# A change to a kernel

A Trainium2 kernel in raw Bass. Each change is traced through the code before it is run; then its result is given, and at the end why.

## The inputs

From the reference program:

~~~python
D_MODEL = 1024
BATCH = 1
SEQ = 1024
DEPTH = 1
DEC_BATCH = 8
DEC_SEQ = 8
PAST_LEN = 1024
PAGE_SIZE = 128
D_RNN = D_MODEL
N_RNN_BLOCKS = 8
RNN_BLOCK = D_RNN // N_RNN_BLOCKS
CONV_W = 4
RG_C = 8.0
N_HEADS = 8
HEAD_DIM = 64
KV_DIM = 2 * HEAD_DIM
D_ATTN = N_HEADS * KV_DIM
D_FF = 3 * D_MODEL
FFN_CONV_W = 3
N_BUCKETS = 32
MAX_DISTANCE = 128
Q_BLOCK = 128
EPS = 1e-6
D_IN = D_RNN + 3 * D_ATTN + 2 * D_MODEL
kernel_name = 'hawk_diffattn_gated_merge_convffn_step'
~~~

The reference program's inputs, by name, type and shape:

~~~text
x_prompt: float32 [1, 1024, 1024]
x_sample: float32 [8, 8, 1024]
cache_k: float32 [1, 80, 128, 8, 128]
cache_v: float32 [1, 80, 128, 8, 128]
page_table: int32 [8, 8]
state_rglru_h: float32 [1, 8, 1024]
state_rglru_conv: float32 [1, 8, 3, 1024]
state_ffn_conv: float32 [1, 8, 2, 6144]
w_in: float32 [1, 1024, 6144]
conv_w: float32 [1, 4, 1024]
conv_b: float32 [1, 1024]
rg_w_a: float32 [1, 8, 128, 128]
rg_b_a: float32 [1, 1024]
rg_w_x: float32 [1, 8, 128, 128]
rg_b_x: float32 [1, 1024]
rg_a_param: float32 [1, 1024]
lambda_q1: float32 [1, 64]
lambda_k1: float32 [1, 64]
lambda_q2: float32 [1, 64]
lambda_k2: float32 [1, 64]
subln_g: float32 [1, 128]
rel_bias: float32 [32, 8]
w_out: float32 [1, 1024, 1024]
norm_attn: float32 [1, 1024]
norm_ffn: float32 [1, 1024]
w_up: float32 [1, 1024, 6144]
ffn_conv_w: float32 [1, 3, 6144]
ffn_conv_b: float32 [1, 6144]
w_down: float32 [1, 3072, 1024]
norm_final: float32 [1024]
~~~

## The kernel

This version passes the check below. Parts that the changes do not touch are left out, as marked.

~~~python
import math
from contextlib import ExitStack, contextmanager
import numpy as np
import concourse.bass as bass
from concourse import mybir
F32 = mybir.dt.float32
F32R = mybir.dt.float32r
I32 = mybir.dt.int32
ALU = mybir.AluOpType
ACT = mybir.ActivationFunctionType
D = 1024
SEQ = 1024
DEC_B, DEC_T = 8, 8
# ... lines 14 to 19 left out
CONV_W = 4
DFF = 3 * D
# ... lines 22 to 29 left out
PROMPT_OF = [384, 384, 256]
# ... lines 31 to 55 left out
def flat(ap):
    names = " ".join(f"d{i}" for i in range(len(ap.shape) - 1))
    return ap.rearrange(f"{names} n -> ({names}) n")
# ... lines 59 to 62 left out
    return bass.AP(tensor=ap.tensor, offset=ap.offset, ap=[[0, parts], [1, n]])
def norm_tiles(nc, sb, sem, name, load, gain, dst_hi, dst_lo, ident, ps, NT=9):
# ... lines 65 to 86 left out
    with nc.Block() as block:
# ... lines 88 to 96 left out
        def _(act):
            act.wait_ge(eps_set, 1)
            def body(ts, sample):
# ... lines 100 to 107 left out
                for u, t in enumerate(ts):
                    for q in range(2):
                        act.wait_ge(t_done, 2 * t + q + 1 + 4)
                        act.activation(
                            dst_hi[:, 4 * q:4 * q + 4, bass.ds(128 * t, n)],
                            ps[:, 2 * u + q, :].rearrange("p (k n) -> p k n", k=4)[:, :, 0:n],
                            ACT.Copy).then_inc(hi_done, 1)
            pairs(act, body)
        @block.vector
        def _(dve):
            dve.memset(eps[:, :], EPS).then_inc(eps_set, 1)
            dve.sem_inc(xn_done, 2)
            dve.sem_inc(lo_done, 4)
# ... lines 121 to 140 left out
        def _(pe):
            pe.sem_inc(t_done, 4)
# ... lines 143 to 154 left out
def setup(nc, sb, sem, ins, c):
# ... lines 156 to 172 left out
    ps = c.ps
# ... lines 174 to 196 left out
    with nc.Block() as block:
        @block.sync
        def _(sp):
            for name in ("conv_w", "conv_b", "rg_b_a", "rg_b_x", "rg_a_param"):
                r, n = ROW[name]
                sp.dma_start(prow[r:r + n, :], flat(ins[name])).then_inc(prm_in, 16)
            r, n = ROW["h0"]
            sp.dma_start(prow[r:r + n, :], flat(ins["state_rglru_h"])).then_inc(prm_in, 16)
            r, n = ROW["conv_state"]
            sp.dma_start(prow[r:r + n, :], flat(ins["state_rglru_conv"])).then_inc(prm_in, 16)
# ... lines 207 to 211 left out
            sp.dma_start(frow[0:FCONV_W, :], flat(ins["ffn_conv_w"])).then_inc(frow_in, 16)
            sp.dma_start(frow[FCONV_W:FCONV_W + 1, :], flat(ins["ffn_conv_b"])).then_inc(frow_in, 16)
            sp.dma_start(frow[FCONV_W + 1:FROW, :], flat(ins["state_ffn_conv"])).then_inc(frow_in, 16)
# ... lines 215 to 229 left out
        def _(pool):
            pool.memset(c.ident[:, :], 0.0).then_inc(id_zero, 1)
# ... lines 232 to 267 left out
            def link(ins_):
                n[0] += 1
                ins_.then_inc(chain, 1)
                dve.wait_ge(chain, n[0])
# ... lines 272 to 321 left out
    ring, tbank = {}, {}
# ... lines 323 to 336 left out
def heads(nc, sb, sem, ins, outs, c):
    ps = c.ps
    ring = [ps[:, 0, :], ps[:, 1, :]]
    S = [ps[:, 2:4, :].rearrange("p a n -> p (a n)"), ps[:, 4:6, :].rearrange("p a n -> p (a n)")]
# ... lines 341 to 383 left out
    tmp8 = sb("tmp8", [128, DEC_B], F32)
    NST = 1 + DEC_B + (CONV_W - 1) * (1 + DEC_B)
    stc = sb("stc", [128, NST], F32)
    st_rows = sb("st_rows", [NST, 128], F32)
# ... lines 388 to 394 left out
    bias_in = sem("bias_in")
# ... lines 396 to 430 left out
    ta_done = sem("ta_done")
    m2_done = sem("m2_done")
# ... lines 433 to 438 stand in the diff
    mg_out = sem("mg_out")
    setup_done = sem("heads_fill")
# ... lines 441 to 456 left out
    with nc.Block() as block:
        @block.sync
        def _(sp):
            k_rows = outs["k_rows_prompt"].rearrange("o b (t p) h n -> p (o b t) h n", p=128)
            v_rows = outs["v_rows_prompt"].rearrange("o b (t p) h n -> p (o b t) h n", p=128)
            k_new = outs["k_rows_sample"].rearrange("o b t h n -> (o b t) h n")
            v_new = outs["v_rows_sample"].rearrange("o b t h n -> (o b t) h n")
            def load_w(f, g):
                col = 128 * f + (COL0[g % 6] + 128 * (g // 6))
                sp.dma_start(w_raw[:, g % 3, :, :], w_in[:, :, bass.ds(col, 128)]).then_inc(raw_in[g % 3], 16)
            def body(f, last):
                sp.wait_ge(ttr_done, prev(f, 16, 15))
                sp.dma_start(bias[:, :], c.bias_tiles_dram[bass.ds(f, 1), :, :]
                             .rearrange("a p n -> p (a n)")).then_inc(bias_in, 16)
                sp.wait_ge(rglo_done, prev(f, 1, 0))
                for i, name in enumerate(("rg_w_a", "rg_w_x")):
                    sp.dma_start(rg_raw[:, i, :], ins[name][0, bass.ds(f, 1), :, :]
                                 .rearrange("a p n -> p (a n)")).then_inc(rg_in, 16)
                m = 0
                for s in TURN:
                    if s[0] == "W":
# ... lines 478 to 481 left out
                    if s[0] == "TR":
# ... lines 483 to 486 left out
                        sp.dma_start(big[:, b0:b0 + nb, bass.ds(f, 1), :].rearrange("p t h n -> p t (h n)"),
                                     rows[:, m % 2, 0:nb, :]).then_inc(rows_out[m % 2], 16)
                        if s[2] == 2:
                            sp.dma_start(new[:, bass.ds(f, 1), :].rearrange("p h n -> p (h n)"),
                                         rows[0:NS, m % 2, 2, :]).then_inc(rows_out[m % 2], 16)
                        m += 1
                    if s[0] == "ST":
                        sp.wait_ge(str_done, now(f, 1, 0))
                        at = 0
                        for name, n in (("rglru_h_prompt", 1), ("rglru_h_sample", DEC_B),
                                        ("rglru_conv_prompt", 3), ("rglru_conv_sample", 3 * DEC_B)):
                            sp.dma_start(flat(outs[name])[:, bass.ds(128 * f, 128)], st_rows[at:at + n, :])\
                              .then_inc(st_out, 16)
# ... lines 500 to 504 left out
            sp.sem_inc(mg_out, 16)
            sp.sem_inc(st_out, 64)
            for u in range(2):
                sp.sem_inc(rows_out[u], 64)
# ... lines 509 to 514 left out
            sp.wait_ge(st_out, 64 * (H + 1))
# ... lines 516 to 518 left out
        def _(act):
            act.sem_inc(whi_done, 6)
            act.sem_inc(rst_done, 4)
            act.wait_ge(setup_done, 2)
            def split_w(f, g, ahead):
# ... lines 524 to 532 left out
                act.activation(w_hi[:, g % 2, :, :], w_raw[:, g % 3, :, :], ACT.Copy).then_inc(whi_done, 1)
            split_w(0, K_, False)
            def body(f, last):
                chain = [0]
                def link(ins_):
                    chain[0] += 1
                    ins_.then_inc(act_chain, 1)
                    act.wait_ge(act_chain, ACT_LINKS * f + chain[0])
                m = 0
                for s in TURN:
                    if s[0] == "W" and not (last and s[1] == K_):
                        split_w(f, s[1], s[1] == K_)
                    elif s[0] == "RW":
                        act.wait_ge(rg_in, 32 * f + 32)
                        act.wait_ge(ring_done, prev(f, NRING, RING[("G", 2, "i")]))
                        act.activation(rg_hi[:, :, :], rg_raw[:, :, :], ACT.Copy).then_inc(rghi_done, 1)
                    elif s[0] == "P":
                        g, cc = s[1:]
                        off, n = CHUNKS[cc]
                        np_ = PROMPT_OF[cc]
# ... lines 553 to 555 left out
                        if g == K_:
                            if cc == 0:
                                act.wait_ge(ttr_done, prev(f, 16, 15))
                            act.activation(k_hi[:, off:off + np_], src[:, 0:np_], ACT.Copy).then_inc(khi_done, 1)
# ... lines 560 to 562 left out
                        elif g == V_:
                            act.wait_ge(t_done, cur(f, NTB, TBANK[("TR", K_, cc + 1)] if cc < 2
                                                    else TBANK[("TR", V_, 0)]))
                            act.activation(kvf[:, (3 + cc) % 2, 0:n], src[:, 0:n], ACT.Copy).then_inc(vf_done, 1)
                            act.wait_ge(vf_done, now(f, 3, cc))
                            act.sem_inc(ring_free[e % 2], 1)
                        elif g == XR:
                            if cc == 0:
                                act.wait_ge(y_done, prev(f, 3, 2))
                                act.wait_ge(st_done, prev(f, 1, 0))
# ... lines 573 to 578 left out
                            act.activation(xe[:, base:base + np_], src[:, 0:np_], ACT.Copy).then_inc(xr_done, 1)
                            act.wait_ge(xr_done, now(f, 3, cc))
                            act.sem_inc(ring_free[e % 2], 1)
                        elif g == GA:
# ... lines 583 to 586 left out
                            act.sem_inc(ring_free[e % 2], 1)
                        elif g == GB:
                            act.activation(gb[:, off:off + n], src[:, 0:n], ACT.Sigmoid).then_inc(gb_done, 1)
                            act.wait_ge(gb_done, now(f, 3, cc))
                            act.sem_inc(ring_free[e % 2], 1)
                        if g == XR:
# ... lines 593 to 595 left out
                            act.activation(xc_hi[:, cc % 2, 0:n], xc[:, cc % 2, 0:n], ACT.Copy).then_inc(xchi_done, 1)
                    elif s[0] == "G":
                        cc = s[1]
                        off, n = CHUNKS[cc]
                        for part, dst, name in (("r", rr, "rg_b_a"), ("i", ii, "rg_b_x")):
# ... lines 601 to 607 left out
                            act.sem_inc(ring_free[e % 2], 1)
# ... lines 609 to 613 left out
                    elif s[0] == "TR":
# ... lines 615 to 621 left out
                        act.activation(rows[:, m % 2, 0:nb, :],
                                       tb[:, 0:128 * nb].rearrange("p (b n) -> p b n", b=nb),
                                       ACT.Copy).then_inc(row_done, 1)
                        if g == V_:
# ... lines 626 to 628 left out
                            act.activation(v_hi[:, b0:b0 + nb, :],
                                           tb[:, 0:128 * nb].rearrange("p (b n) -> p b n", b=nb),
                                           ACT.Copy).then_inc(vhi_done, 1)
                        else:
                            act.wait_ge(row_done, now(f, 6, m))
                            act.sem_inc(t_free, 1)
                        m += 1
                    elif s[0] == "ST":
                        act.wait_ge(t_done, cur(f, NTB, TBANK[s]))
                        act.wait_ge(st_out, 64 * f + 64)
                        act.activation(st_rows[:, :], tb[0:NST, 0:128], ACT.Copy).then_inc(str_done, 1)
                        act.wait_ge(str_done, now(f, 1, 0))
                        act.sem_inc(t_free, 1)
# ... lines 642 to 648 left out
                    elif s[0] == "TW":
# ... lines 650 to 655 left out
                        act.activation(wt_hi[:, 4 * part:4 * part + nb, 128 * (j % 2):128 * (j % 2) + 128],
                                       tb[:, 0:128 * nb].rearrange("p (b n) -> p b n", b=nb),
                                       ACT.Copy).then_inc(wthi_done, 1)
                    elif s[0] == "PV":
# ... lines 660 to 663 left out
                        act.activation(oT[:, :], ob[:, 0:256], ACT.Copy).then_inc(sq_done, 1)
# ... lines 665 to 672 left out
        def _(dve):
            dve.memset(eps[:, :], EPS).then_inc(setup_done, 1)
            dve.memset(xe[:, 0:CONV_W - 1], 0.0).then_inc(setup_done, 1)
            dve.sem_inc(wlo_done, 6)
            dve.sem_inc(rglo_done, 1)
            dve.sem_inc(t_free, NTB)
            dve.sem_inc(ttr_done, 16)
            dve.sem_inc(on_done, 4)
            dve.sem_inc(xclo_done, 3)
            dve.sem_inc(y_done, 3)
            dve.sem_inc(st_done, 1)
            for u in range(2):
                dve.sem_inc(ring_free[u], NRING // 2)
# ... lines 686 to 690 left out
            def body(f, last):
                chain = [0]
                def link(ins_):
                    chain[0] += 1
                    ins_.then_inc(dve_chain, 1)
                    dve.wait_ge(dve_chain, DVE_LINKS * f + chain[0])
                m = 0
                for s in TURN:
                    if s[0] == "W" and not (last and s[1] == K_):
                        split_w(f, s[1], s[1] == K_)
                    elif s[0] == "RW":
# ... lines 702 to 708 left out
                        dve.tensor_copy(xs[:, :, 0:CONV_W - 1], hp[:, r0:r0 + 3 * DEC_B]
                                        .rearrange("p (b t) -> p b t", b=DEC_B)).then_inc(hp_done, 1)
                    elif s[0] == "P" and s[1] in (K_, Q_):
                        g, cc = s[1:]
                        off, n = CHUNKS[cc]
                        np_ = PROMPT_OF[cc]
# ... lines 715 to 741 left out
                        dve.sem_inc(ring_free[e % 2], 1)
                    elif s[0] == "P" and s[1] == XR:
                        cc = s[2]
                        off, n = CHUNKS[cc]
                        np_ = PROMPT_OF[cc]
# ... lines 747 to 770 left out
                    elif s[0] == "G":
                        cc = s[1]
                        off, n = CHUNKS[cc]
                        np_ = PROMPT_OF[cc]
# ... lines 775 to 783 left out
                        if cc == 2:
                            a_s = aa[:, np_:n].rearrange("p (b t) -> p b t", b=DEC_B)[:, :, 0]
                            b_s = ii[:, np_:n].rearrange("p (b t) -> p b t", b=DEC_B)[:, :, 0]
                            h0 = hp[:, ROW["h0"][0]:ROW["h0"][0] + DEC_B]
# ... lines 788 to 794 left out
                        else:
                            link(dve.tensor_copy(stc[:, 0:1], yy[:, np_ - 1:np_]))
                            link(dve.tensor_copy(stc[:, 1:1 + DEC_B], yy[:, np_:n]
                                                 .rearrange("p (b t) -> p b t", b=DEC_B)[:, :, DEC_T - 1]))
                            at = 1 + DEC_B
                            link(dve.tensor_copy(stc[:, at:at + 3], xe[:, SEQ:SEQ + 3]))
                            dve.tensor_copy(stc[:, at + 3:NST].rearrange("p (b t) -> p b t", b=DEC_B),
                                            xs[:, :, DEC_T:DEC_T + 3]).then_inc(st_done, 1)
# ... lines 803 to 805 left out
                    elif s[0] == "TR" and s[1] == V_:
# ... lines 807 to 813 left out
                    elif s[0] == "QK":
# ... lines 815 to 817 left out
                        if j == 0:
                            dve.wait_ge(bias_in, 16 * f + 16)
                        dve.wait_ge(qk_done, now(f, 8, j))
                        if j == 0:
                            dve.wait_ge(t_done, prev(f, NTB, TBANK[("TW", 7, 1)]))
# ... lines 823 to 829 stand in the diff
                                                     accum_out=mx[:, i:i + 1]).then_inc(ttr_done, 1)
                        dve.wait_ge(ttr_done, cur(f, 16, 2 * j + 1))
                        dve.tensor_scalar(nmx[:, :], mx[:, :], -1.0, None, ALU.mult).then_inc(nmx_done, 1)
# ... lines 833 to 839 left out
                    elif s[0] == "TW":
# ... lines 841 to 846 left out
                    elif s[0] == "SS":
# ... lines 848 to 853 left out
                    elif s[0] == "FG":
# ... lines 855 to 859 left out
                        link(dve.tensor_copy(c.gb_new[:, bass.ds(f, 1), :].rearrange("p a n -> p (a n)"),
# ... lines 861 to 865 left out
        def _(pe):
            pe.sem_inc(ring_done, NRING)
            pe.sem_inc(t_done, NTB)
            pe.sem_inc(pv_done, 4)
            def body(f, last):
                for s in TURN:
# ... lines 872 to 883 left out
                    elif s[0] == "G":
# ... lines 885 to 896 left out
                    elif s[0] == "TR":
# ... lines 898 to 904 left out
                        for b, n, _ in blocks_of(cc):
                            last_ = pe.transpose(tb[0:n, b:b + 128], kvf[:, slot, b:b + n], c.ident[:, :])
                        last_.then_inc(t_done, 1)
# ... lines 908 to 914 stand in the diff
                        nk = 256 * (j // 2 + 1)
                        if j == 0:
# ... lines 917 to 927 left out
                    elif s[0] == "TW":
# ... lines 929 to 932 left out
                        for b in range(nb):
                            kb = 4 * part + b
                            last_ = pe.transpose(tb[:, 128 * b:128 * (b + 1)], E[0][:, 128 * kb:128 * (kb + 1)],
                                                 c.ident[:, :])
                        last_.then_inc(t_done, 1)
                    elif s[0] == "PV":
# ... lines 939 to 948 left out
                    elif s[0] == "SS":
# ... lines 950 to 959 left out
def sampled(nc, sb, sem, ins, outs, c):
    ps = c.ps
# ... lines 962 to 966 left out
    ptab = sb("ptab", [1, DEC_B * NPAGES], I32)
# ... lines 968 to 1013 left out
    pt_done = sem("pt_done")
    pthi_done = sem("pthi_done")
    ptlo_done = sem("ptlo_done")
# ... lines 1017 to 1020 left out
    sq_done = sem("s_sq_done")
    ss_done = sem("s_ss_done")
# ... lines 1023 to 1028 stand in the diff
        body(0, 0)
        body(1, 1)
        with eng.Fori(1, 3) as i:
            for u in range(2):
                body(2 * i + u, u)
        for b in range(6, DEC_B + 2):
            body(b, b % 2)
    def has(b, d):
        return not isinstance(b, int) or 0 <= b - d < DEC_B
    with nc.Block() as block:
        @block.sync
        def _(sp):
# ... lines 1041 to 1045 left out
            def page_of(b, n):
                return sp.value_load(ptab[0:1, bass.ds(NPAGES * b + n, 1)], min_val=0,
                                     max_val=ins["cache_k"].shape[1] - 1)
            def load(page, pool, dst, done):
                sp.dma_start(dst, pool[0, bass.ds(page, 1), :, :, :].rearrange("a p h n -> p (a h n)"))\
# ... lines 1051 to 1058 left out
            v_new = outs["v_rows_sample"].rearrange("o b t h n -> (o b t) (h n)")
            def body(b, u):
                if has(b, 1):
# ... lines 1062 to 1071 left out
                    sp.dma_start(vn_raw[:, :], v_new[bass.ds(DEC_T * bv, DEC_T), :]).then_inc(vn_in, 16)
# ... lines 1073 to 1081 left out
        def _(pe):
            def body(b, u):
                for h in range(H + 1):
                    if h < H and has(b, 0):
                        if h == 0:
                            pe.wait_ge(k_in[u], 16 * NPAGES // 2 * (b - u) + 16 * NPAGES)
                        for hf in range(2):
                            if not (isinstance(b, int) and b == 0 and h == 0):
                                pe.wait_ge(ktlo_done, 16 * b + 2 * h + hf - 1)
                            for n in range(4):
                                last = pe.transpose(tb[hf][:, 128 * n:128 * (n + 1)],
                                                    k_raw[:, u, 4 * hf + n, 128 * h:128 * (h + 1)], c.ident[:, :])
# ... lines 1094 to 1105 left out
                                last = pe.matmul(S3[:, cc, :], q[:, 128 * g:128 * (g + 1)], k[:, g % 2, keys],
                                                 start=(g == 0 and x == 0), stop=(g == H - 1 and x == 2))
                        last.then_inc(qkh_done, 1)
# ... lines 1109 to 1115 stand in the diff
                        last.then_inc(ot_done, 1)
                    if h == 5 and has(b, 1):
                        pe.wait_ge(c_done, b)
# ... lines 1119 to 1124 left out
                        pe.matmul(ptn, P[:, PAST:NKEYS], C[:, :], start=True, stop=True,
                                  skip_group_check=True).then_inc(pt_done, 1)
                if has(b, 1):
                    pe.wait_ge(ptlo_done, 2 * b)
# ... lines 1129 to 1145 left out
        def _(act):
            act.wait_ge(s_fill, 4)
            def queries(b):
                for m in range(2):
                    part = slice(64 * m, 64 * m + 64)
                    act.activation(qd_hi[part, :].rearrange("p (h x) -> p h x", h=H)[:, :, 8 * m:8 * m + 8],
                                   c.q_new[part, :, bass.ds(DEC_T * b, DEC_T)], ACT.Copy).then_inc(qdhi_done, 1)
            queries(0)
            def body(b, u):
                for h in range(H):
                    if has(b, 0):
                        for hf in range(2):
# ... lines 1158 to 1160 left out
                            act.activation(kt_hi[:, h % 2, 512 * hf:512 * (hf + 1)], tb[hf], ACT.Copy)\
                               .then_inc(kthi_done, 1)
                        act.activation(kt_hi[:, h % 2, PAST:NKEYS], c.k_new[:, h, bass.ds(DEC_T * b, DEC_T)],
                                       ACT.Copy).then_inc(ktn_hi, 1)
                    if has(b, 1):
# ... lines 1166 to 1168 left out
                        act.activation(v_hi[:, h, :], v_raw[:, h % 2, :], ACT.Copy).then_inc(vhi_done, 1)
                        if h == 0:
                            act.wait_ge(vn_in, 16 * b)
                            act.activation(vn_hi[:, :], vn_raw[:, :], ACT.Copy).then_inc(vnhi_done, 1)
                    if h == 3 and has(b, 2):
                        act.wait_ge(ot_done, b - 1)
                        diag = bass.AP(tensor=pt.tensor, offset=pt.offset, ap=[list(pt.ap[0]), [NS + DEC_T, H], [1, DEC_T]])
                        act.activation(oT[:, :, bass.ds(DEC_T * (b - 2), DEC_T)], diag, ACT.Copy).then_inc(ots_done, 1)
                    if h == 5 and has(b, 1):
                        act.wait_ge(pt_done, b)
                        act.activation(pt_hi[:, 0:NPAGES, :], pt.rearrange("p (n k) -> p n k", n=NPAGES), ACT.Copy)\
                           .then_inc(pthi_done, 1)
                        act.activation(pt_hi[0:DEC_T, NPAGES, :], ptn, ACT.Copy).then_inc(pthi_done, 1)
# ... lines 1182 to 1187 left out
                if has(b, 1):
# ... lines 1189 to 1191 left out
                    act.activation(o2s[:, :], o2, ACT.Copy).then_inc(o2_done, 1)
            all_turns(act, body)
            act.wait_ge(ots_done, DEC_B)
# ... lines 1195 to 1200 left out
        def _(dve):
            n_ = [0]
            def link(ins_):
                n_[0] += 1
                ins_.then_inc(chain, 1)
                dve.wait_ge(chain, n_[0])
# ... lines 1207 to 1213 left out
            dve.sem_inc(s_fill, 1)
            def queries(b):
                for m in range(2):
# ... lines 1217 to 1219 left out
                    dve.tensor_tensor(qd_lo[part, :].rearrange("p (h x) -> p h x", h=H)[view],
                                      c.q_new[part, :, bass.ds(DEC_T * b, DEC_T)],
# ... lines 1222 to 1224 left out
            def body(b, u):
                for h in range(H):
                    if has(b, 0):
# ... lines 1228 to 1233 left out
                        dve.tensor_tensor(kt_lo[:, h % 2, PAST:NKEYS], c.k_new[:, h, bass.ds(DEC_T * b, DEC_T)],
# ... lines 1235 to 1243 left out
                    if h == 5 and has(b, 1):
                        dve.wait_ge(pthi_done, 2 * b)
                        dve.tensor_tensor(pt_lo[:, 0:NPAGES, :], pt.rearrange("p (n k) -> p n k", n=NPAGES),
                                          pt_hi[:, 0:NPAGES, :].bitcast(F32), ALU.subtract).then_inc(ptlo_done, 1)
                        dve.tensor_tensor(pt_lo[0:DEC_T, NPAGES, :], ptn, pt_hi[0:DEC_T, NPAGES, :].bitcast(F32),
                                          ALU.subtract).then_inc(ptlo_done, 1)
                if has(b, 0):
# ... lines 1251 to 1257 stand in the diff
                                             accum_out=mx[:, 0:1]).then_inc(ttr_done, 1)
                    dve.wait_ge(ttr_done, b + 1)
                    dve.tensor_scalar(mx[:, 1:2], mx[:, 0:1], -1.0, None, ALU.mult).then_inc(nmx_done, 1)
# ... lines 1261 to 1271 left out
            n_[0] = 3 + 2 * DEC_B
# ... lines 1273 to 1278 left out
def out_projection(nc, sb, sem, ins, c):
    ps = c.ps
# ... lines 1281 to 1305 left out
    xp, xs = flat(ins["x_prompt"]), flat(ins["x_sample"])
# ... lines 1307 to 1315 left out
    with nc.Block() as block:
        @block.sync
        def _(sp):
# ... lines 1319 to 1325 left out
            def body(t, u):
# ... lines 1327 to 1330 left out
                sp.dma_start(raw[:, u, :, 0:n], merged[:, :, bass.ds(128 * t, n)]).then_inc(raw_in[u], 16)
                src = xs[:, :] if n == NS else xp[bass.ds(128 * t, 128), :]
                sp.dma_start(c.x2[0:n, bass.ds(t, 1), :].rearrange("p a n -> p (a n)"), src).then_inc(x_in[u], 16)
            all_turns(sp, body)
        @block.scalar
        def _(act):
# ... lines 1337 to 1341 left out
            def split(t, u):
# ... lines 1343 to 1345 left out
                act.activation(m_hi[:, u, :, 0:n], raw[:, u, :, 0:n], ACT.Copy).then_inc(hi_done, 1)
            split(0, 0)
            def body(t, u):
                if not (isinstance(t, int) and t > 7):
                    split(t + 1, 1 - u)
                if not (isinstance(t, int) and t == 0):
                    s, v = t - 1, 1 - u
                    for q in range(2):
                        n = NS if isinstance(t, int) and t == 9 else 128
                        act.wait_ge(t_done, 2 * s + q + 5)
                        act.activation(c.h2_hi[:, 4 * q:4 * q + 4, bass.ds(128 * s, n)],
                                       ps[:, 4 + 2 * v + q, :].rearrange("p (k n) -> p k n", k=4)[:, :, 0:n],
                                       ACT.Copy).then_inc(h2hi_done, 1)
# ... lines 1359 to 1369 left out
        def _(dve):
            dve.memset(eps[:, :], EPS).then_inc(eps_set, 1)
            dve.sem_inc(x2_done, 2)
            dve.sem_inc(h2lo_done, 4)
# ... lines 1374 to 1384 left out
            def body(t, u):
# ... lines 1386 to 1397 left out
                if not (isinstance(t, int) and t > 8):
                    n = nrow(t)
                    x2 = c.x2[0:n, bass.ds(t, 1), :].rearrange("p a n -> p (a n)")
# ... lines 1401 to 1411 left out
        def _(pe):
            pe.sem_inc(mm_done, 2)
            pe.sem_inc(t_done, 4)
            def body(t, u):
# ... lines 1416 to 1426 left out
                if not (isinstance(t, int) and t == 0):
# ... lines 1428 to 1431 left out
                    for q in range(2):
                        for k in range(4):
                            last = pe.transpose(ps[:, 4 + 2 * v + q, 128 * k:128 * k + n],
                                                xn[0:n, v, 512 * q + 128 * k:512 * q + 128 * (k + 1)],
                                                c.ident[0:n, 0:n])
                        last.then_inc(t_done, 1)
            all_turns(pe, body)
GF = 3
NG = DFF // 128 // GF
NT = 9
NUP = 6 * GF
def mixer(nc, sb, sem, ins, outs, c):
    ps = c.ps
    raw = sb("f_raw", [128, 3, KT, 128], F32)
# ... lines 1446 to 1451 left out
    gl = sb("gl", [128, NTOK], F32)
    yc = sb("yc", [128, 2, 384], F32)
# ... lines 1454 to 1461 stand in the diff
    prm_done = sem("f_prm_done")
    whi_done = sem("f_whi_done")
    wlo_done = sem("f_wlo_done")
# ... lines 1465 to 1470 left out
    av_done = sem("av_done")
    ahi_done = sem("ahi_done")
# ... lines 1473 to 1480 stand in the diff
    LINKS = c.mixer_links
    w_up = ins["w_up"].rearrange("o (k p) n -> p (o k) n", p=128)
    w_dn = ins["w_down"].rearrange("o (k p) n -> p (o k) n", p=128)
    turn = []
    for j in range(GF):
        for p in range(2):
            for cc in range(3):
                turn.append(("U", j, p, cc))
                if cc == 0:
                    turn.append(("W", 2 * j + p + 1))
                if j == 0 and p == 0 and cc == 1:
                    turn.append(("DN",))
                if j > 0 and p == 0 and cc == 1:
# ... lines 1494 to 1500 stand in the diff
        body(0)
        with eng.Fori(1, NG - 1) as f:
            body(f)
        body(NG - 1)
    def first(f):
        return isinstance(f, int) and f == 0
    def last_(f):
        return isinstance(f, int) and f == NG - 1
    def wait_before(eng, semaphore, f, per, i, back):
        if not (first(f) and i - back < 0):
            eng.wait_ge(semaphore, per * f + i - back + 1)
    with nc.Block() as block:
        @block.sync
        def _(sp):
            sp.dma_start(fprm[:, :, :, :], c.fprm_dram.rearrange("p (a k r) -> p a k r", a=2, r=FROW))\
              .then_inc(prm_in, 16)
            def load(f, r):
                kind, i = raws[r % NRAW]
                f = f + r // NRAW
                if kind == "W":
                    f = f + i // (2 * GF)
                    i = i % (2 * GF)
                    col = 128 * GF * f + (128 * (i // 2) + DFF * (i % 2))
                    sp.dma_start(raw[:, (r + 1) % 3, :, :], w_up[:, :, bass.ds(col, 128)])\
                      .then_inc(raw_in[(r + 1) % 3], 16)
                else:
                    sp.dma_start(raw[:, (r + 1) % 3, :, :].rearrange("p k n -> p (k n)"),
                                 w_dn[:, bass.ds(GF * f + i, 1), :].rearrange("p a n -> p (a n)"))\
                      .then_inc(raw_in[(r + 1) % 3], 16)
# ... lines 1530 to 1558 stand in the diff
        def _(pe):
            def down(f):
                pe.wait_ge(alo_done, 3 * GF * (f + 1))
                pe.wait_ge(dlo_done, GF * (f + 1))
                for t in range(NT):
                    n = NS if t == NT - 1 else 128
                    for hf in range(2):
                        e = 2 * t + hf
                        pe.wait_ge(add_done, 2 * NT * f + e + 1)
                        for j in range(GF):
                            for i, (a, w) in enumerate(((a_hi, d_hi), (a_hi, d_lo), (a_lo, d_hi))):
                                l_ = pe.matmul(ps[0:n, 3 + e % 3, :], a[:, j, 128 * t:128 * t + n],
# ... lines 1571 to 1578 stand in the diff
                        off, n = CHUNKS[cc]
                        if cc == 0:
                            pe.wait_ge(wlo_done, 2 * GF * f + 2 * j + p + 1)
                        wait_before(pe, cv_done, f, NUP, e, 3)
                        for k in range(KT):
                            for i, (w, x) in enumerate(((w_hi, c.h2_hi), (w_hi, c.h2_lo), (w_lo, c.h2_hi))):
                                l_ = pe.matmul(ps[:, e % 3, 0:n], w[:, p, k, :], x[:, k, off:off + n],
                                               start=(k == 0 and i == 0), stop=(k == KT - 1 and i == 2))
                        l_.then_inc(up_done, 1)
# ... lines 1588 to 1599 stand in the diff
        def _(act):
            act.wait_ge(prm_in, 16)
            def split_up(f, i, r):
                raw_wait(act, f, r)
                if not (first(f) and i < 2):
# ... lines 1605 to 1617 stand in the diff
                        if j == 0 and not first(f):
                            act.wait_ge(dn_done, 2 * NT * f)
# ... lines 1620 to 1631 stand in the diff
                        act.wait_ge(up_done, NUP * f + e + 1)
                        act.wait_ge(prm_done, 2 * GF * f + 2 * j + p + 1)
                        if not (first(f) and e < 2):
# ... lines 1635 to 1651 left out
                        else:
                            act.wait_ge(av_done, 3 * GF * f + 3 * j + cc + 1)
                            if j == 0 and cc == 0 and not first(f):
                                act.wait_ge(dn_done, 2 * NT * f)
                            act.activation(a_hi[:, j, off:off + n], yc[:, e % 2, 0:n], ACT.Copy)\
# ... lines 1657 to 1662 stand in the diff
            dve.wait_ge(prm_in, 16)
            def add(f):
                for t in range(NT):
# ... lines 1666 to 1676 left out
            def body(f):
                n_ = [0]
                def link(ins_):
                    n_[0] += 1
                    ins_.then_inc(chain, 1)
                    dve.wait_ge(chain, LINKS * f + n_[0])
                e = m = r = 0
                for s in turn:
                    if s[0] == "W":
# ... lines 1686 to 1688 left out
                    elif s[0] == "DW":
# ... lines 1690 to 1694 left out
                    elif s[0] == "DN" and not first(f):
                        add(f - 1)
                    elif s[0] == "U":
                        j, p, cc = s[1:]
                        off, n = CHUNKS[cc]
                        np_ = PROMPT_OF[cc]
# ... lines 1701 to 1703 left out
                        if cc == 0:
                            if not (first(f) and 2 * j + p < 2):
                                dve.wait_ge(y_done, NUP * f + 3 * (2 * j + p - 1))
                            dve.tensor_copy(prm[:, p, :], fprm[:, p, bass.ds(GF * f + j, 1), :]
# ... lines 1708 to 1710 left out
                        link(dve.scalar_tensor_tensor(out=y[:, 1:np_], in0=x[:, 0:np_ - 1], scalar=w[1],
                                                      in1=y[:, 1:np_], op0=ALU.mult, op1=ALU.add))
                        link(dve.scalar_tensor_tensor(out=y[:, 2:np_], in0=x[:, 0:np_ - 2], scalar=w[0],
                                                      in1=y[:, 2:np_], op0=ALU.mult, op1=ALU.add))
# ... lines 1715 to 1720 left out
                        if cc < 2:
                            link(dve.tensor_copy(carry[:, cc % 2, :], x[:, np_ - 2:np_]))
                        else:
                            xs = x[:, np_:n].rearrange("p (b t) -> p b t", b=DEC_B)
                            ys = y[:, np_:n].rearrange("p (b t) -> p b t", b=DEC_B)
                            state = prm[:, p, FCONV_W + 1:FROW].rearrange("p (b t) -> p b t", b=DEC_B)
                            for out_, in_, k in ((ys[:, :, 1:], xs[:, :, 0:DEC_T - 1], 1),
                                                 (ys[:, :, 2:], xs[:, :, 0:DEC_T - 2], 0),
# ... lines 1729 to 1737 stand in the diff
                        dve.sem_inc(cv_done, 1)
                        if p == 1:
                            dve.wait_ge(gl_done, 3 * GF * f + 3 * j + cc + 1)
# ... lines 1741 to 1747 left out
            add(NG - 1)
def final_norm(nc, sb, sem, ins, outs, c):
# ... lines 1750 to 1761 left out
    yp, ys = flat(outs["y_prompt"]), flat(outs["y_sample"])
# ... lines 1763 to 1812 left out
def build(nc, ins, outs):
# ... lines 1814 to 1819 left out
    with ExitStack() as whole:
        def scope(stack):
            return lambda name, shape, dt: stack.enter_context(nc.sbuf_tensor(name, shape, dt))
        @contextmanager
        def semaphores():
            with ExitStack() as stack:
                mine = []
                def sem(name):
                    mine.append(stack.enter_context(nc.semaphore(name)))
                    return mine[-1]
# ... lines 1830 to 1835 left out
        sb = scope(whole)
        c.ps = whole.enter_context(nc.psum_tensor("ps", [128, 8, 512], F32))
        c.ident = sb("ident", [128, 128], F32)
# ... lines 1839 to 1850 left out
        with ExitStack() as part:
# ... lines 1852 to 1859 left out
            with ExitStack() as inner, semaphores() as sem:
                norm_tiles(nc, scope(inner), sem, "n1", load, ins["norm_attn"], c.h_hi, c.h_lo, c.ident, c.ps)
            with ExitStack() as inner, semaphores() as sem:
                heads(nc, scope(inner), sem, ins, outs, c)
        with ExitStack() as part, semaphores() as sem:
            sampled(nc, scope(part), sem, ins, outs, c)
        upto_merge.close()
        with ExitStack() as part:
# ... lines 1868 to 1872 left out
            with ExitStack() as inner, semaphores() as sem:
                mixer(nc, scope(inner), sem, ins, outs, c)
            with ExitStack() as inner, semaphores() as sem:
                final_norm(nc, scope(inner), sem, ins, outs, c)
# ... lines 1877 to 1879 left out
def kernel(**inputs):
# ... lines 1881 to 1883 left out
    arrays, ins, outs = {}, {}, {}
# ... lines 1885 to 1888 left out
    for name, a in arrays.items():
        ins[name[3:]] = nc.dram_tensor(name, a.shape, mybir.dt.from_np(a.dtype), kind="ExternalInput").ap()
    for name, shape in OUTPUTS:
        outs[name] = nc.dram_tensor("out_" + name, shape, F32, kind="ExternalOutput").ap()
# ... lines 1893 to 1895 left out
~~~

## The check

Each version is built for the chip and then run in the instruction-level simulator with its race detector on. The run must end, and the outputs must be finite and agree with the reference within bounds. A version can fail by a data race, a semaphore race, a deadlock, NaN or inf, wrong values, a read of memory that it has not written, or a refusal by the build. The simulator fills memory that was never written with NaN and refuses most reads of bytes that still belong to an earlier tile.

## Change 1, to the kernel above

~~~diff
--- before.py
+++ after.py
@@ -433,6 +433,8 @@
     m_done = sem("m_done")
     y_done = sem("y_done")
     st_done = sem("st_done")
+    pe_settled = sem("pe_settled")
+    dve_settled = sem("dve_settled")
     str_done = sem("str_done")
     st_out = sem("st_out")
     mg_done = sem("mg_done")
@@ -823,7 +825,7 @@
                         else:
                             q = 1 if ("TW", j - 1, 1) in TBANK else 0
                             dve.wait_ge(t_done, cur(f, NTB, TBANK[("TW", j - 1, q)]))
-                        dve.wait_ge(bias_in, 16)
+                        dve.sem_inc(dve_settled, 1)
                         for i in range(2):
                             dve.tensor_tensor_reduce(out=E[i][:, 0:n], in0=S[i][:, 0:n], in1=bias[:, c0:c0 + n],
                                                      scale=1.0, scalar=-3e38, op0=ALU.add, op1=ALU.max,
@@ -908,7 +910,7 @@
                     elif s[0] == "ST":
                         pe.wait_ge(st_done, cur(f, 1, 0))
                         pe.wait_ge(t_free, NTB * f + NTB + TBANK[s])
-                        pe.wait_ge(st_done, 1)
+                        pe.sem_inc(pe_settled, 1)
                         pe.transpose(tb[0:NST, 0:128], stc[:, :], c.ident[:, :]).then_inc(t_done, 1)
                     elif s[0] == "QK":
                         j = s[1]
@@ -1023,6 +1025,8 @@
     rst_done = sem("s_rst_done")
     mgn_done = sem("mgn_done")
     mgn_out = sem("mgn_out")
+    pe_settled = sem("s_pe_settled")
+    dve_settled = sem("s_dve_settled")
     chain = sem("s_chain")
     achain = sem("s_achain")
     def all_turns(eng, body):
@@ -1109,7 +1113,7 @@
                     if h == 3 and has(b, 2):
                         pe.wait_ge(o2_done, b - 1)
                         pe.wait_ge(ptlo_done, 2 * (b - 1))
-                        pe.wait_ge(ptlo_done, 2)
+                        pe.sem_inc(pe_settled, 1)
                         for g in range(H):
                             last = pe.transpose(pt[:, NS * g:NS * (g + 1)], o2s[:, 128 * g:128 * (g + 1)],
                                                 c.ident[0:NS, 0:NS])
@@ -1251,7 +1255,7 @@
                     dve.wait_ge(qkh_done, 8 * b + 8)
                     if has(b, 1):
                         dve.wait_ge(pt_done, b)
-                        dve.wait_ge(pt_done, 1)
+                        dve.sem_inc(dve_settled, 1)
                     dve.tensor_tensor_reduce(out=P[:, :].rearrange("p (a n) -> p a n", a=3), in0=S3,
                                              in1=sbias[:, :].rearrange("p (a n) -> p a n", a=3), scale=1.0,
                                              scalar=-3e38, op0=ALU.add, op1=ALU.max,
@@ -1454,8 +1458,8 @@
     carry = sb("f_carry", [128, 2, 2], F32)
     fprm = sb("fprm", [128, 2, DFF // 128, FROW], F32)
     NST = (FCONV_W - 1) * (1 + DEC_B)
-    stc = sb("f_stc", [128, 2, NST], F32)
-    st_rows = sb("f_st_rows", [NST, 2, 128], F32)
+    stc = sb("f_stc", [128, 2 * GF, NST], F32)
+    st_rows = sb("f_st_rows", [NST, 2, 128 * GF], F32)
     prm = sb("f_prm", [128, 2, FROW], F32)
     raw_in = [sem(f"f_raw_in{u}") for u in range(3)]
     prm_in = sem("f_prm_in")
@@ -1473,8 +1477,10 @@
     alo_done = sem("alo_done")
     stc_done = sem("f_stc_done")
     st_t = sem("f_st_t")
+    pe_settled = sem("f_pe_settled")
+    sp_settled = sem("f_sp_settled")
     str_done = sem("f_str_done")
-    st_out = [sem("f_st_out0"), sem("f_st_out1")]
+    st_out = sem("f_st_out")
     dn_done = sem("dn_done")
     add_done = sem("add_done")
     chain = sem("f_chain")
@@ -1494,7 +1500,6 @@
                     turn.append(("DW", j - 1))
                 if j == GF - 1 and p == 1 and cc == 1:
                     turn.append(("DW", GF - 1))
-            turn.append(("ST", j, p))
     raws = [s for s in turn if s[0] in ("W", "DW")]
     NRAW = len(raws)
     def all_turns(eng, body):
@@ -1530,29 +1535,32 @@
             sp.dma_start(raw[:, 0, :, :], w_up[:, :, 0:128]).then_inc(raw_in[0], 16)
             load(0, 0)
             load(0, 1)
+            def store_states(f):
+                sp.wait_ge(str_done, f + 1)
+                sp.sem_inc(sp_settled, 1)
+                for p in range(2):
+                    col = 128 * GF * f + DFF * p
+                    sp.dma_start(flat(outs["ffn_conv_prompt"])[:, bass.ds(col, 128 * GF)],
+                                 st_rows[0:2, p, :]).then_inc(st_out, 16)
+                    sp.dma_start(flat(outs["ffn_conv_sample"])[:, bass.ds(col, 128 * GF)],
+                                 st_rows[2:NST, p, :]).then_inc(st_out, 16)
             def body(f):
-                m = r = 0
+                r = 0
                 for s in turn:
                     if s[0] in ("W", "DW"):
                         if not (last_(f) and (r + 2 >= NRAW or raws[r + 2] == ("W", 2 * GF))):
-                            kind, i = ("W", 0) if r == 0 else raws[r - 1]
+                            kind, i = raws[r - 1] if r > 0 else ("W", 0) if first(f) else ("DW", -1)
                             if kind == "W":
                                 sp.wait_ge(wlo_done, 2 * GF * f + i + 1)
                             else:
                                 sp.wait_ge(dlo_done, GF * f + i + 1)
                             load(f, r + 2)
                         r += 1
-                    if s[0] == "ST":
-                        sp.wait_ge(str_done, 2 * GF * f + m + 1)
-                        col = 128 * GF * f + (128 * s[1] + DFF * s[2])
-                        sp.dma_start(flat(outs["ffn_conv_prompt"])[:, bass.ds(col, 128)],
-                                     st_rows[0:2, m % 2, :]).then_inc(st_out[m % 2], 16)
-                        sp.dma_start(flat(outs["ffn_conv_sample"])[:, bass.ds(col, 128)],
-                                     st_rows[2:NST, m % 2, :]).then_inc(st_out[m % 2], 16)
-                        m += 1
+                    if s[0] == "DN" and not first(f):
+                        store_states(f - 1)
             all_turns(sp, body)
-            for u in range(2):
-                sp.wait_ge(st_out[u], 32 * GF * NG)
+            store_states(NG - 1)
+            sp.wait_ge(st_out, 64 * NG)
         def raw_wait(eng, f, r):
             eng.wait_ge(raw_in[(r + 1) % 3], 16 * (NRAW // 3) * f + 16 * ((r + 1) // 3) + 16)
         @block.tensor
@@ -1571,8 +1579,16 @@
                                                w[:, j, 512 * hf:512 * (hf + 1)],
                                                start=(j == 0 and i == 0), stop=(j == GF - 1 and i == 2))
                         l_.then_inc(dn_done, 1)
+                pe.wait_ge(stc_done, 2 * GF * (f + 1))
+                if not first(f):
+                    pe.wait_ge(str_done, f)
+                pe.sem_inc(pe_settled, 1)
+                for i in range(2 * GF):
+                    l_ = pe.transpose(ps[0:NST, 6 + i % 2, 128 * (i // 2):128 * (i // 2 + 1)], stc[:, i, :],
+                                      c.ident[:, :])
+                l_.then_inc(st_t, 1)
             def body(f):
-                e = m = 0
+                e = 0
                 for s in turn:
                     if s[0] == "U":
                         j, p, cc = s[1:]
@@ -1588,12 +1604,6 @@
                         e += 1
                     elif s[0] == "DN" and not first(f):
                         down(f - 1)
-                    elif s[0] == "ST":
-                        pe.wait_ge(stc_done, 2 * GF * f + m + 1)
-                        wait_before(pe, str_done, f, 2 * GF, m, 1)
-                        pe.wait_ge(stc_done, 1)
-                        pe.transpose(ps[0:NST, 6, 0:128], stc[:, m % 2, :], c.ident[:, :]).then_inc(st_t, 1)
-                        m += 1
             all_turns(pe, body)
             down(NG - 1)
         @block.scalar
@@ -1605,13 +1615,20 @@
                     act.wait_ge(up_done, NUP * f + 3 * (i - 1))
                 act.activation(w_hi[:, i % 2, :, :], raw[:, (r + 1) % 3, :, :], ACT.Copy).then_inc(whi_done, 1)
             split_up(0, 0, -1)
+            def state_rows(f):
+                act.wait_ge(st_t, f + 1)
+                if not first(f):
+                    act.wait_ge(st_out, 64 * f)
+                act.activation(st_rows[:, :, :], ps[0:NST, 6:8, 0:128 * GF], ACT.Copy).then_inc(str_done, 1)
             def body(f):
-                e = m = r = 0
+                e = r = 0
                 for s in turn:
                     if s[0] == "W":
                         if not (s[1] == 2 * GF and last_(f)):
                             split_up(f, s[1], r)
                         r += 1
+                    elif s[0] == "DN" and not first(f):
+                        state_rows(f - 1)
                     elif s[0] == "DW":
                         j = s[1]
                         raw_wait(act, f, r)
@@ -1620,12 +1637,6 @@
                         act.activation(d_hi[:, j, :], raw[:, (r + 1) % 3, :, :].rearrange("p k n -> p (k n)"),
                                        ACT.Copy).then_inc(dhi_done, 1)
                         r += 1
-                    elif s[0] == "ST":
-                        act.wait_ge(st_t, 2 * GF * f + m + 1)
-                        if not (first(f) and m < 2):
-                            act.wait_ge(st_out[m % 2], 32 * (GF * f + m // 2))
-                        act.activation(st_rows[:, m % 2, :], ps[0:NST, 6, 0:128], ACT.Copy).then_inc(str_done, 1)
-                        m += 1
                     elif s[0] == "U":
                         j, p, cc = s[1:]
                         off, n = CHUNKS[cc]
@@ -1657,6 +1668,7 @@
                                .then_inc(ahi_done, 1)
                         e += 1
             all_turns(act, body)
+            state_rows(NG - 1)
         @block.vector
         def _(dve):
             dve.sem_inc(add_done, 3)
@@ -1729,9 +1741,10 @@
                                                  (ys[:, :, 0:2], state, 0), (ys[:, :, 0:1], state[:, :, 1:2], 1)):
                                 link(dve.scalar_tensor_tensor(out=out_, in0=in_, scalar=w[k], in1=out_,
                                                               op0=ALU.mult, op1=ALU.add))
-                            wait_before(dve, st_t, f, 2 * GF, 2 * j + p, 2)
-                            link(dve.tensor_copy(stc[:, m % 2, 0:2], x[:, np_ - 2:np_]))
-                            dve.tensor_copy(stc[:, m % 2, 2:NST].rearrange("p (b t) -> p b t", b=DEC_B),
+                            if m == 0 and not first(f):
+                                dve.wait_ge(st_t, f)
+                            link(dve.tensor_copy(stc[:, m, 0:2], x[:, np_ - 2:np_]))
+                            dve.tensor_copy(stc[:, m, 2:NST].rearrange("p (b t) -> p b t", b=DEC_B),
                                             xs[:, :, DEC_T - 2:DEC_T]).then_inc(stc_done, 1)
                             dve.wait_ge(stc_done, 2 * GF * f + m + 1)
                             m += 1
~~~

### Trace

1. Diff by hunk.
- `heads`: semaphores `pe_settled` and `dve_settled`. DVE's `wait_ge(bias_in, 16)` and PE's `wait_ge(st_done, 1)` each become a `sem_inc`.
- `sampled`: the same two names. `wait_ge(ptlo_done, 2)` and `wait_ge(pt_done, 1)` each become a `sem_inc`.
- `mixer` buffers: `stc` [128, 6, 18], `st_rows` [18, 2, 384], one `st_out`, two settle semaphores.
- `turn` loses `("ST", j, p)`.
- SP: `store_states`, and a new condition for the first load of a turn.
- PE: six transposes at the end of `down`, into banks 6 and 7.
- ACT: `state_rows` at `DN`. DVE: `stc[:, m]` with a wait on `st_t` at m = 0.

2. Do the four removed waits order anything? In QK, `if j == 0: dve.wait_ge(bias_in, 16 * f + 16)` already gives at least 16. In ST, `pe.wait_ge(st_done, cur(f, 1, 0))` stands above, and it must exceed the one prefill increment to be the current value. In `sampled`, `has(b, 2)` means b >= 2, so `2 * (b - 1)` >= 2, and `has(b, 1)` makes `pt_done` >= b >= 1. All four were implied.

3. Can the settle increments create a semaphore race? No printed line waits on them, and each belongs to one engine. They claim no completion, so the warning that a sequencer increment does not signal engine completion (the Trainium skill's PSUM page) has nothing to act on. The scope's clearing lines are left out.

4. Indices. GF = 3, NG = 8, NST = 2 * 9 = 18. DVE's `m` runs 0..5 as 2j+p, incremented once per `cc == 2`. PE transpose i goes to bank `6 + i % 2`, which is 6+p, at columns `128 * (i // 2)`, which is 128j. ACT copies `ps[0:NST, 6:8, 0:384]` to `st_rows`, [18, 2, 384] on both sides. SP stores plane p at `384 * f + 3072 * p`, 384 wide. The old column was 384f + 128j + 3072p, so the values agree. The last end is 2688 + 3072 + 384 = 6144 = 2·DFF.

5. Is every PSUM byte read also written? i = 0, 2, 4 fill bank 6 columns 0..383, and i = 1, 3, 5 fill bank 7. The outputs are 18 partitions by 128 columns. A later transpose that clears written bits in the bank leaves the earlier data (same PSUM page). Up uses banks `e % 3` and down uses `3 + e % 3`, so banks 6 and 7 have no other printed user in the mixer. All operands are fp32, with PE output in PSUM and ACT reading it: legal.

6. RAW on `stc`. `down(f)` waits `stc_done >= 6(f+1)`. `down(0)`, called in turn 1, needs 6: all of turn 0. The first copy is linked and the second carries the increment, so both halves have landed. `down(7)` needs 48, and 8 turns give 48.

7. WAR on `stc`. DVE in turn f overwrites slot 0 at U(0,0,2) after `dve.wait_ge(st_t, f)`. The last transpose of `down(f-1)` raises `st_t` to f. Matmuls complete in program order (TensorE page), so one increment covers all six reads. Slots 1..5 follow on the same queue.

8. WAR on banks 6 and 7 against ACT. `down(f)` waits `str_done >= f`; `state_rows(f-1)` raises it to f. For `down(0)` inside Fori the index is an expression, so `first` is false and the wait is for 0, which passes harmlessly. ACT's read waits `st_t >= f+1`, so no bank collision occurs.

9. `st_rows`. ACT waits `st_out >= 64 * f`. Only f groups of four DMAs can have been issued then, because group f needs `str_done >= f+1`. Can a later DMA's early engine increments fill the count? No, since 64f is the total of everything issued. SP's final wait is 512 = 4·16·8.

10. Deadlock at `DN` of turn f? PE `down(f-1)` needs `alo_done` 9f and `dlo_done` 3f from turn f-1, and `add_done` from DVE's `add(f-1)`. DVE reaches that after U(0,0,0), W1 and U(0,0,1), as do PE and ACT. ACT now blocks for `st_t >= f`. Does `down` need later ACT work? ACT's next item, U(0,0,2), waits for an up matmul that PE issues only after `down`, so nothing before it could rely on that item. SP blocks on `str_done >= f` with W1, W2 and W3 already issued; its next load, DW0, is used at U(1,0,1). No cycle. DVE's wait for `st_t` comes after `add(f-1)`, so it closes too. After the loop come `down(7)`, `state_rows(7)`, `store_states(7)` and `add(7)`, the same pattern.

11. Did the removed ST waits protect raw slots? `raws` = W1, W2, W3, DW0, W4, W5, DW1, W6, DW2, so NRAW = 9. At r = 0, load(f, 2) fills slot 0. In turn f >= 1 slot 0 held raws[8] = DW2, slot (8+1)%3 = 0. The old `wlo_done >= 6f+1` covered only W6 in slot 2, and SP's wait for the last ST covered DW2. With that gone, the new `("DW", -1)` gives `dlo_done >= 3f`: exactly DW2 of the previous turn, both halves split. In turn 0 slot 0 held W0, covered by `wlo_done >= 1`. Other r values keep their waits.

12. Other orders that ST carried. `w_hi` is guarded by `up_done >= 18f + 3(i-1)`, `d_hi` and `a_hi` by `dn_done`, the up banks by `cv_done`, `prm` by `y_done`. `gl` for the next j follows ACT's wait on `av_done`. The waits on `y` and `yc` are partly left out, but the old ST increment preceded the `alo` work of its chunk, so it did not cover that work.

13. Chain count: the two `stc` writes still contain one `link`, so `LINKS` is unchanged. SBUF grows by 4·18·4 = 288 bytes plus 512·4 = 2048 bytes per partition. The total cannot be formed from the printed lines. Semaphores grow by two in `heads` and `sampled` and one in `mixer`.

14. Weighing. No fault was found. The riskiest access is the r = 0 load into raw slot 0, closed by `("DW", -1)`, that is `dlo_done >= GF * f`. Next is the batched `stc` reuse, closed by `dve.wait_ge(st_t, f)`. What remains open is space and the hidden lines. The forecast is that it passes.

Verdict before the run: it passes the check (chance of passing: 88 in 100).

### Result

The version passed the check.

## Why change 1 passed

A near version failed with a data race:

~~~text
RaceCondition: Single-core race (core 0)
WRITE(f_raw) without proper synchronization with prior op WRITE(f_raw) that updates f_raw_in0 to 64, but this WRITE only waited on f_raw_in0 >= 48. Both are SDMA packets (numbered per (queue, engine) ring, over the whole run, in the order their producers registered them): prior is packets on HWDGE queue of SP (qSPDynamicHW) engines 0,1,2,3,4,5,6,7,8,9,10,11,12,13,14,15 (#386 on engine 0); current is packets on HWDGE queue of SP (qSPDynamicHW) engines 0,1,2,3,4,5,6,7,8,9,10,11,12,13,14,15 (#389 on engine 0): same ring (engine 0), but no packet from #386 up to (not including) #389 carries DMB or [cut]
[cut]
~~~

From that version to this one:

~~~diff
--- before.py
+++ after.py
@@ -1550,5 +1550,5 @@
                     if s[0] in ("W", "DW"):
                         if not (last_(f) and (r + 2 >= NRAW or raws[r + 2] == ("W", 2 * GF))):
-                            kind, i = ("W", 0) if r == 0 else raws[r - 1]
+                            kind, i = raws[r - 1] if r > 0 else ("W", 0) if first(f) else ("DW", -1)
                             if kind == "W":
                                 sp.wait_ge(wlo_done, 2 * GF * f + i + 1)
~~~

The fragile point is the first load of each mixer turn. `raws` is W1, W2, W3, DW0, W4, W5, DW1, W6, DW2. The load at r = 0 refills slot 0 of `raw`, which in every turn but the first last held DW2 of the previous turn.

In the passing kernel, SP's wait on `str_done` for the last `("ST", j, p)` covered this. It came after ACT's copy and PE's transpose, which waited for a `stc_done` that DVE raises after its DW2 item. The change drops that tuple. `store_states` cannot replace it, because SP meets W1 before DN.

The near version waited only for `wlo_done >= 6f + 1`, whose newest split is W6, in slot 2. Slot 0's semaphore counts W0 16, W3 32, W5 48, DW2 64. The message says just this: the prior write takes `f_raw_in0` to 64, and the new one is ordered only after 48. The rule, from the message, is that the later write must be synchronized with the earlier one. The Trainium skill's DMA page agrees: one queue does not order two DMAs, and the completion semaphore does.

The passing line picks `("DW", -1)` when r = 0 and f is not the first, giving `dlo_done >= GF * f`, the count through the previous DW2. Turn 0 keeps W0 with `wlo_done >= 1`.

The trace in hindsight. The forecast was right, and step 11 decided it: it named the wait that went with the ST items, the uncovered DW2 in slot 0, and the condition that restores the order. The near version's message confirms it, since 16 + 3·16 = 64 against 48. Recounting agrees: 6144 columns, 512 on `st_out`, 288 and 2048 bytes. Step 11 rests on DVE's DW lines, which are left out, for what `dlo_done` counts; step 2 takes the value of `cur(f, 1, 0)` from an unprinted helper. The pass settles, for the simulator and the build, the open space total and the hidden waits on `y` and `yc`. The chip itself: not run.

To carry over. When a change removes or batches a step that made the DMA-issuing queue wait, list each later load on that queue and check that a remaining wait covers the last user of the very slot it refills, above all at the turn boundary, where that user may be of another kind.
